# A change to a kernel

A Trainium2 kernel in Tile. Each change is traced through the code before it is run; then its result is given, and at the end why.

## The inputs

From the reference program:

~~~python
D_MODEL = 1024
BATCH = 1
SEQ = 512
DEPTH = 1
ATT_HEADS = 16
ATT_KV_HEADS = 2
ATT_HEAD_DIM = 64
WINDOW = 128
ATT_BLOCK = 128
ROPE_THETA = 10000.0
ML_HEADS = 4
ML_DQK = 128
ML_DV = 256
ML_CHUNK = 64
CONV_WIDTH = 4
MEM_LEN = 256
X_HEADS = 4
X_HEAD_DIM = D_MODEL // X_HEADS
N_GROUPS = 8
EXPERTS_PER_GROUP = 8
N_EXPERTS = N_GROUPS * EXPERTS_PER_GROUP
TOP_K = 2
D_EXPERT = 256
MOE_BLOCK = 128
ALPHA = (2 * DEPTH) ** 0.25
BETA = (8 * DEPTH) ** -0.25
LN_EPS = 1e-5
RMS_EPS = 1e-6
ATT_Q_W = ATT_HEADS * ATT_HEAD_DIM
ATT_KV_W = ATT_KV_HEADS * ATT_HEAD_DIM
ML_QK_W = ML_HEADS * ML_DQK
ML_V_W = ML_HEADS * ML_DV
IN_WIDTHS = (ATT_Q_W, ATT_KV_W, ATT_KV_W, ML_QK_W, ML_QK_W, ML_V_W, ML_V_W, ML_HEADS, ML_HEADS, D_MODEL, D_MODEL)
IN_WIDTH = ATT_Q_W + 2 * ATT_KV_W + 2 * ML_QK_W + 2 * ML_V_W + 2 * ML_HEADS + 2 * D_MODEL
kernel_name = 'hybrid_swa_mlstm_hmoe_deepnorm'
_first_inputs = setup_inputs
~~~

The reference program's inputs, by name, type and shape:

~~~text
x: float32 [1, 512, 1024]
mem: float32 [1, 256, 1024]
positions: int32 [1, 512]
w_in: float32 [1, 1024, 6408]
attn_sinks: float32 [1, 16]
conv_w: float32 [1, 4, 1024]
conv_b: float32 [1, 1024]
b_igate: float32 [1, 4]
b_fgate: float32 [1, 4]
ml_norm_g: float32 [1, 1024]
w_att_branch: float32 [1, 1024, 1024]
w_ml_branch: float32 [1, 1024, 1024]
w_mix_out: float32 [1, 1024, 1024]
ln1_g: float32 [1, 1024]
ln1_b: float32 [1, 1024]
w_xq: float32 [1, 1024, 1024]
w_xkv: float32 [1, 1024, 2048]
w_xo: float32 [1, 1024, 1024]
ln2_g: float32 [1, 1024]
ln2_b: float32 [1, 1024]
w_router_group: float32 [1, 1024, 8]
b_router_group: float32 [1, 8]
w_router_expert: float32 [1, 1024, 64]
b_router_expert: float32 [1, 64]
w_gate: float32 [1, 64, 1024, 256]
w_up: float32 [1, 64, 1024, 256]
w_down: float32 [1, 64, 256, 1024]
ln3_g: float32 [1, 1024]
ln3_b: float32 [1, 1024]
~~~

## The kernel

This version passes the check below. Parts that the changes do not touch are left out, as marked.

~~~python
import math
from contextlib import ExitStack
import numpy as np
import concourse.bass as bass
import concourse.tile as tile
from concourse import mybir
from concourse._compat import with_exitstack
F32 = mybir.dt.float32
F32R = mybir.dt.float32r
BF16 = mybir.dt.bfloat16
I32 = mybir.dt.int32
U32 = mybir.dt.uint32
AF = mybir.ActivationFunctionType
ALU = mybir.AluOpType
AX = mybir.AxisListType
PSUM = bass.MemoryType.PSUM
P = 128
D = 1024
S = 512
NT = S // P
NK = D // P
MEM = 256
ALPHA = 2.0 ** 0.25
LN_EPS = 1e-5
RMS_EPS = 1e-6
NEG = -1.0e30
# ... lines 27 to 38 stand in the diff
    res, pos = {}, 0
    for c in cols:
        res[c] = list(range(pos, pos + COLS[c][0]))
        pos += COLS[c][0]
    assert pos == NE
    return [res[c] for c in range(NMAIN)]
OFF = dict(aq=0, ak=1024, av=1152, mq=1280, mk=1792, mv=2304, mo=3328, mi=4352, mf=4356, ga=4360, gm=5384)
@with_exitstack
def tile_layer(ctx, tc, x, mem, positions, w_in, attn_sinks, conv_w, conv_b, b_igate, b_fgate, ml_norm_g,
               w_att_branch, w_ml_branch, w_mix_out, ln1_g, ln1_b, w_xq, w_xkv, w_xo, ln2_g, ln2_b,
               w_router_group, b_router_group, w_router_expert, b_router_expert, w_gate, w_up, w_down,
               ln3_g, ln3_b, invf, places, out, taps=None, stop_after=None):
    nc = tc.nc
    V, A, G, T = nc.vector, nc.scalar, nc.gpsimd, nc.tensor
    x = x[0]
    mem = mem[0]
    out = out[0]
    (w_in, attn_sinks, conv_w, conv_b, b_igate, b_fgate, ml_norm_g, w_att_branch, w_ml_branch, w_mix_out,
     ln1_g, ln1_b, w_xq, w_xkv, w_xo, ln2_g, ln2_b, w_router_group, b_router_group, w_router_expert,
     b_router_expert, w_gate, w_up, w_down, ln3_g, ln3_b) = [a[0] for a in (
         w_in, attn_sinks, conv_w, conv_b, b_igate, b_fgate, ml_norm_g, w_att_branch, w_ml_branch, w_mix_out,
         ln1_g, ln1_b, w_xq, w_xkv, w_xo, ln2_g, ln2_b, w_router_group, b_router_group, w_router_expert,
         b_router_expert, w_gate, w_up, w_down, ln3_g, ln3_b)]
    def tap(name, ap):
        if taps is not None and name in taps:
# ... lines 64 to 66 left out
    const = ctx.enter_context(tc.tile_pool(name="const", bufs=1))
    keep = ctx.enter_context(tc.tile_pool(name="keep", bufs=1))
    ident = const.tile([P, P], F32, name="ident")
    G.memset(ident, 0.0)
    G.affine_select(out=ident, in_=ident, pattern=[[-1, P]], compare_op=ALU.not_equal, fill=1.0, base=0,
                    channel_multiplier=1)
    def rsqrt_cols(dst, src, n):
        G.tensor_tensor(dst, src, pow_h.to_broadcast([P, n]) if n > 1 else pow_h, ALU.pow)
    class LayerNorm:
        def __init__(self, pool, r, g_bc, b_bc, name, eps=LN_EPS):
# ... lines 77 to 79 left out
        def stats(self, c):
            V.bn_stats(self.st[:, c, :], self.r[:, c * 512:(c + 1) * 512])
        def scales(self):
            pool, name = self.pool, self.name
            mv = self.mv = pool.tile([P, 2], F32, name=f"ln_mv{name}", tag="ln_mv", bufs=4)
            V.bn_aggr(mv, self.st)
            ve = pool.tile([P, 1], F32, name=f"ln_ve{name}", tag="ln_ve")
            V.tensor_scalar(ve, mv[:, 1:2], self.eps, None, op0=ALU.add)
            self.rs = pool.tile([P, 1], F32, name=f"ln_rs{name}", tag="ln_rs", bufs=4)
            rsqrt_cols(self.rs, ve, 1)
            self.nb = pool.tile([P, 1], F32, name=f"ln_nb{name}", tag="ln_nb", bufs=4)
            V.scalar_tensor_tensor(self.nb, mv[:, 0:1], -1.0, self.rs, op0=ALU.mult, op1=ALU.mult)
        def rows(self, on="vg"):
            r = self.r
            if on == "g":
                A.activation(r, r, AF.Identity, bias=self.nb, scale=self.rs)
                for c in (slice(0, 512), slice(512, 1024)):
# ... lines 97 to 99 left out
            h0, h1_ = slice(0, 640), slice(640, 1024)
            A.activation(r[:, h0], r[:, h0], AF.Identity, bias=self.nb, scale=self.rs)
            A.activation(r[:, h1_], r[:, h1_], AF.Identity, bias=self.nb, scale=self.rs)
# ... lines 103 to 109 left out
    wslots = []
    wpools = ctx.enter_context(ExitStack())
    def open_slots(n):
        pool = wpools.enter_context(tc.tile_pool(name=f"wp{len(wslots)}", bufs=1, side="right", reuse_waits="tile"))
        for i in range(n):
            wslots.append((pool, f"ws{len(wslots)}"))
    class WeightStream:
        def __init__(self, order):
            self.order, self.next, self.tiles, self.total = order, 0, {}, None
        def slot(self):
            pos, what = self.order[self.next]
            pool, tag = wslots[self.next % (self.total or len(wslots))]
            self.next += 1
            return pos, what, pool.tile([P, 2048], F32, name=f"w{what}{pos}", tag=tag), self.expert(pos)
        def ahead(self, upto):
            last = len(self.order) - COLS[-1][0]
            while self.next < min(upto, last):
                pos, what, t, e = self.slot()
                if what == 'd':
                    nc.sync.dma_start(t, w_down[e].rearrange("(p k) f -> p (k f)", k=2))
                    v = t.rearrange("p (k f) -> p k f", k=2)
                else:
                    src = w_gate if what == 'g' else w_up
                    nc.sync.dma_start(t, src[e].rearrange("(p k) f -> p (k f)", k=NK))
                    v = t.rearrange("p (k f) -> p k f", k=NK)
                self.tiles[(pos, what)] = v
            if upto >= len(self.order) and self.next == last:
                todo = []
                while self.next < len(self.order):
                    pos, what, t, e = self.slot()
# ... lines 140 to 148 stand in the diff
    order = [(p_, what) for c in (0, 1) for what in 'gu' for p_ in col_pos[c]]
    order += [(p_, 'd') for c in (0, 1) for p_ in col_pos[c]]
    order += [(p_, what) for ps_ in col_pos[2:] for what in 'gud' for p_ in ps_]
    wstream = WeightStream(order)
    wstream.expert = lambda pos: pos
    BIGN = 4112
    strm = ctx.enter_context(tc.tile_pool(name="strm", bufs=2))
    poolY = ctx.enter_context(tc.tile_pool(name="bigY", bufs=2))
    poolH = ctx.enter_context(tc.tile_pool(name="bigH", bufs=1))
    pa = ctx.enter_context(ExitStack())
    psA = pa.enter_context(tc.tile_pool(name="psA", bufs=4, space=PSUM))
    psB = pa.enter_context(tc.tile_pool(name="psB", bufs=4, space=PSUM))
    stack1 = pa.enter_context(ExitStack())
    poolP = stack1.enter_context(tc.tile_pool(name="bigP", bufs=5))
    def bigtile(pool, name, dt=F32, cols=4096):
        t = pool.tile([P, BIGN], dt, name=name, tag="big")
        return t[:, :cols]
    def kview(t):
        return t.rearrange("p (k n) -> p k n", k=NK)
    scope = ExitStack()
    pa.enter_context(scope)
    work = scope.enter_context(tc.tile_pool(name="work_a", bufs=2))
# ... lines 171 to 173 left out
    def wchunk(w_ap, k0, nk, segs, res=None):
# ... lines 175 to 183 left out
        if res is None:
# ... lines 185 to 190 left out
        A.copy(hi, raw)
        (G if i % 4 == 3 else V).tensor_tensor(lo, raw, hi.bitcast(F32), ALU.subtract)
        return hi, lo
    def mm3(ps, sh, sl, mh, ml, first, last):
        T.matmul(ps, lhsT=sh, rhs=mh, start=first, stop=False)
        T.matmul(ps, lhsT=sh, rhs=ml, start=False, stop=False)
        T.matmul(ps, lhsT=sl, rhs=mh, start=False, stop=last)
    def split(hi, lo, src, scale=None, on=V):
        if scale is None:
            A.copy(hi, src)
            on.tensor_tensor(lo, src, hi.bitcast(F32), ALU.subtract)
        else:
            A.activation(hi, src, AF.Copy, scale=scale)
            V.scalar_tensor_tensor(lo, src, scale, hi.bitcast(F32), op0=ALU.mult, op1=ALU.subtract)
# ... lines 205 to 256 left out
    def step(gen, n):
        for _ in range(n):
            if next(gen, 0) is StopIteration:
# ... lines 260 to 262 left out
    def transposed(src, dst, t, nk=NK, name=""):
        for c in range(nk // 4):
            pt = psB.tile([P, 4, P], F32, name=f"tr{name}{t}{c}", tag="psB")
            for j in range(4):
                k = 4 * c + j
                T.transpose(pt[:, j, :], src[:, k * P:(k + 1) * P], ident)
            dst(c, pt)
    def split_to(hT, lT, t):
        def f(c, pt):
            split(hT[:, 4 * c:4 * c + 4, t * P:(t + 1) * P], lT[:, 4 * c:4 * c + 4, t * P:(t + 1) * P], pt)
        return f
    for t in range(NT):
        xin = work.tile([P, D], F32, name=f"xin{t}", tag="w4", bufs=4)
# ... lines 276 to 279 left out
    def mtile(n, shape=None):
        v = misc[:, mo_[0]:mo_[0] + n]
        mo_[0] += n
        return v if shape is None else v.rearrange(shape[0], **shape[1])
# ... lines 284 to 315 left out
    A.activation(sin_t.rearrange("p t n -> p (t n)"), ang2, AF.Sin)
    V.scalar_tensor_tensor(kk_, ang2, -1.0, ang2, op0=ALU.mult, op1=ALU.max)
    V.tensor_scalar(kk_, kk_, -1.0, math.pi / 2, op0=ALU.mult, op1=ALU.add)
    A.activation(cos_t.rearrange("p t n -> p (t n)"), kk_, AF.Sin)
    def rope(dst, src, t, nh, name):
        c = cos_t[:, t:t + 1, :].to_broadcast([P, nh, 32])
        s = sin_t[:, t:t + 1, :].to_broadcast([P, nh, 32])
        tt = work.tile([P, 4, 8, 32], F32, name=f"rp{name}", tag="w4", bufs=4)[:, :, :nh]
        V.tensor_tensor(tt[:, 0], src[:, :, 0:32], c, ALU.mult)
        V.tensor_tensor(tt[:, 1], src[:, :, 32:64], s, ALU.mult)
        V.tensor_tensor(tt[:, 2], src[:, :, 32:64], c, ALU.mult)
        V.tensor_tensor(tt[:, 3], src[:, :, 0:32], s, ALU.mult)
        G.tensor_tensor(dst[:, :, 0:32], tt[:, 0], tt[:, 1], ALU.subtract)
# ... lines 329 to 337 left out
    qss = [blkq[:, (2 + i) * D:(3 + i) * D].rearrange("p (h a d) -> p h a d", h=8, a=2) for i in range(2)]
    def kv_consume(b, t, ps):
        kr = work.tile([P, 2, 64], F32, name=f"kr{t}", tag="w1", bufs=2)
        rope(kr, ps[:, 0:P].rearrange("p (h d) -> p h d", h=2), t, 2, f"k{t}")
        ks = blkq[:, (2 + t % 2) * D:(2 + t % 2) * D + 512].rearrange("p (a g i d) -> p a g i d", a=2, g=2, i=2)
        for i in range(2):
            A.copy(ks[:, 0, :, i, :], kr)
        for i in range(2):
            V.tensor_tensor(ks[:, 1, :, i, :], kr, ks[:, 0, :, i, :].bitcast(F32), ALU.subtract)
        A.copy(v_sb[:, t, :], ps[:, P:2 * P])
        V.tensor_tensor(gt[:, t, :], ps[:, 2 * P:2 * P + 8], bif, ALU.add)
        pk = psB.tile([P, S], F32, name=f"pk{t}", tag="psB")
        for i in range(4):
            T.transpose(pk[:, i * P:(i + 1) * P], ks.bitcast(F32)[:, i // 2, i % 2].rearrange("p a d -> p (a d)"), ident)
        A.copy(kT[:, :, :, t * P:(t + 1) * P], pk.rearrange("p (a g n) -> p a g n", a=2, g=2))
    with nc.allow_non_contiguous_dma(reason="eight gate columns"):
        run(proj_tok(w_in, [[(OFF['ak'], 256), (OFF['mi'], 8)]], xTh, xTl, range(NT), kv_consume, "kv"))
    def q_consume(b, t, ps):
# ... lines 356 to 358 left out
        split(qs[:, :, 0, :], qs[:, :, 1, :], qr)
        for c in range(2):
            pq = psB.tile([P, 4, P], F32, name=f"pq{b}_{t}{c}", tag="psB")
            for j in range(4):
                T.transpose(pq[:, j, :], qs.bitcast(F32)[:, 4 * c + j].rearrange("p a d -> p (a d)"), ident)
            k = 4 * b + 2 * c
            A.copy(atTh[:, k:k + 2, t * P:(t + 1) * P], pq[:, 0:2])
# ... lines 366 to 373 left out
    def mlstm_gates():
# ... lines 375 to 381 left out
        A.activation(e_, e_, AF.Exp)
        V.tensor_scalar(z_, e_, 2.0, None, op0=ALU.add)
# ... lines 384 to 391 left out
        V.scalar_tensor_tensor(lf, f, 0.0, e_, op0=ALU.min, op1=ALU.subtract)
# ... lines 393 to 400 left out
        V.tensor_tensor(acol, gt[:, :, 0:4], F_, ALU.subtract)
        pa_ = psB.tile([P, S], F32, name="pa_", tag="psB")
        for t in range(NT):
            T.transpose(pa_[:4, t * P:(t + 1) * P], acol[:, t, :], ident)
# ... lines 405 to 407 left out
        V.tensor_tensor_scan(Mx, ar, ar, 0.0, op0=ALU.max, op1=ALU.max)
        Mx2 = work.tile([36, S], F32R, name="Mx2", bufs=1)
        G.memset(Mx2.bitcast(F32), 0.0)
        A.copy(Mx2[0:4], Mx)
        V.tensor_tensor(Mx2[32:36], Mx, Mx2[0:4].bitcast(F32), ALU.subtract)
        pm_ = psB.tile([P, 512], F32, name="pmc", tag="psB")[:, :16].rearrange("p (t h) -> p t h", t=NT)
        for t in range(NT):
            T.transpose(pm_[:, t, :], Mx[:, t * P:(t + 1) * P], ident[:4, :4])
        em = work.tile(sh, F32, name="em", bufs=1)
        V.tensor_tensor(em, F_, pm_, ALU.add)
        A.activation(em, em, AF.Exp, scale=-1.0)
# ... lines 419 to 430 left out
    def conv_gen():
        for m in range(8):
# ... lines 433 to 435 left out
            A.copy(pad[:, 3:S + 3], ps)
# ... lines 437 to 441 left out
    def mv_consume(b, t, ps):
        A.copy(v1[:, t, 2 * b:2 * b + 2, 0:256], ps.rearrange("p (h e) -> p h e", h=2))
# ... lines 444 to 449 left out
    def att_scores(n, g, hq):
# ... lines 451 to 453 left out
        hs = slice(8 * g + 4 * hq, 8 * g + 4 * hq + 4)
# ... lines 455 to 471 left out
        V.tensor_tensor(es, sink_bc[:, hs], mx, ALU.subtract)
        den = work.tile([P, 4], F32, name=f"den{nm}", tag="den")
        for h in range(4):
            A.activation(sm[:, h, k0:], sm[:, h, k0:], AF.Exp, bias=nm_[:, h:h + 1], scale=0.125,
                         accum_out=den[:, h:h + 1])
        A.activation(es, es, AF.Exp)
# ... lines 478 to 482 left out
    def att_values(n, g, hq, sm):
# ... lines 484 to 487 left out
        for c in range(nkt):
            pt = psB.tile([P, 2, 2, P], F32, name=f"pt{nm}{c}", tag="psB")
            for j in range(2):
                for i in range(2):
                    T.transpose(pt[:, j, i, :], sm[:, 2 * i + j, k0 + c * P:k0 + (c + 1) * P], ident)
# ... lines 493 to 499 left out
        ks = slice(4 * g + 2 * hq, 4 * g + 2 * hq + 2)
        split(atTh[:, ks, n * P:(n + 1) * P], atTl[:, ks, n * P:(n + 1) * P], av.rearrange("p (i n) -> p i n", i=2))
# ... lines 502 to 505 left out
    for i, it in enumerate(its):
        sm = att_scores(*it)
        step(f1, 1)
        if prev is not None:
# ... lines 510 to 516 left out
    A.activation(qk, qk, AF.Silu)
    tap("qk", qk)
    y1 = kview(bigtile(poolH, "y1"))
    def branch(w_ap, gate, zh, zl, consume, name):
        for m in range(NK):
            pg = feat_tile(w_in, OFF[gate] + m * P, xTh, xTl, S, f"g{name}{m}")
            s = work.tile([P, S], F32, name=f"sg{name}{m}", tag="w2", bufs=5)
            A.activation(s, pg, AF.Sigmoid)
            yield
            pb = feat_tile(w_ap, m * P, zh, zl, S, f"b{name}{m}")
            consume(m, s, pb)
            yield
    def a_consume(m, s, pb):
        V.tensor_tensor(y1[:, m, :], s, pb, ALU.mult)
# ... lines 531 to 545 left out
    def mlstm_core():
        for h in range(4):
# ... lines 548 to 553 left out
            for i in range(NT):
                A.activation(W[:, WO[i]:WO[i] + P], dg[:, i, :], AF.Exp, bias=acol[:, i, h:h + 1], scale=-1.0)
                if i < NT - 1:
                    A.activation(W[:, WO[i] + P:WO[i] + S - i * P], pm[:, (i + 1) * P:], AF.Exp,
                                 bias=acol[:, i, h:h + 1], scale=-1.0)
# ... lines 559 to 564 left out
            for t in range(NT):
# ... lines 566 to 572 left out
                A.activation(scr, pn[:, :256], AF.Square, accum_out=ssq[:, t, h:h + 1])
# ... lines 574 to 588 left out
    V.tensor_scalar(ssq, ssq, RMS_EPS, None, op0=ALU.add)
    rsm = work.tile([P, NT, 4], F32, name="rsm", bufs=1)
    rsqrt_cols(rsm.rearrange("p t h -> p (t h)"), ssq.rearrange("p t h -> p (t h)"), 16)
# ... lines 592 to 594 left out
    def mo_consume(b, t, ps):
        s = work.tile([P, S], F32, name=f"so{b}{t}", tag="w2", bufs=5)
        A.activation(s, ps, AF.Sigmoid)
# ... lines 598 to 602 left out
        def dst(c, pt):
            for j in range(4):
                k = 4 * b + j
                split(hmTh[:, k, t * P:(t + 1) * P], hmTl[:, k, t * P:(t + 1) * P], pt[:, j, :], gn[:, k:k + 1])
# ... lines 607 to 611 left out
    def m_consume(m, s, pb):
        V.tensor_tensor(s, s, pb, ALU.mult)
        V.tensor_tensor(y1[:, m, :], y1[:, m, :], s, ALU.add)
        split(yTh[:, m, :], yTl[:, m, :], y1[:, m, :])
# ... lines 616 to 619 left out
    small = ctx.enter_context(tc.tile_pool(name="small", bufs=2, reuse_waits="tile"))
    pool2a = ctx.enter_context(tc.tile_pool(name="big2a", bufs=2, reuse_waits="tile"))
    stack2b = pa.enter_context(ExitStack())
    pool2b = stack2b.enter_context(tc.tile_pool(name="big2b", bufs=2, reuse_waits="tile"))
    pa.enter_context(scope)
    work = scope.enter_context(tc.tile_pool(name="work_x", bufs=2, reuse_waits="tile"))
    def bcast(vec, name):
        t = work.tile([P, D], F32, name=name, tag=name, bufs=1)
        nc.scalar.dma_start(t, row(vec).to_broadcast([P, D]))
# ... lines 629 to 641 left out
    def mix_consume(b, t, ps):
        if b == 0:
            lns[t] = LayerNorm(small, h1[:, t, :], gbc1, bbc1, f"1{t}")
            xres[t] = work.tile([P, D], F32, name=f"xres{t}", tag="w4q", bufs=4)
            nc.sync.dma_start(xres[t], x[t * P:(t + 1) * P, :])
        cs = slice(b * 512, (b + 1) * 512)
        V.scalar_tensor_tensor(h1[:, t, cs], xres[t][:, cs], ALPHA, ps, op0=ALU.mult, op1=ALU.add)
        lns[t].stats(b)
# ... lines 650 to 655 left out
    with tc.tile_pool(name="wres1", bufs=2, side="right", reuse_waits="tile") as wres:
# ... lines 657 to 661 left out
        for t in range(2):
            mi_ = work.tile([P, D], F32, name=f"min{t}", tag="w4q", bufs=4)
# ... lines 664 to 671 left out
    def vx_consume(b, t, ps):
        split(*(a[:, t, b * 512:(b + 1) * 512] for a in vx), ps)
    gen = proj_tok(w_xkv, [[(D, 512)], [(D + 512, 512)]], mTh, mTl, (0, 1), vx_consume, "vx")
# ... lines 675 to 690 left out
    for m in range(NK):
        ps = feat_tile(w_xkv, m * P, mTh, mTl, MEM, f"kx{m}")
        split(kx[0][:, m, :], kx[1][:, m, :], ps)
    scope.close()
    pa.enter_context(scope)
    work = scope.enter_context(tc.tile_pool(name="work_y", bufs=2, reuse_waits="tile"))
    oTh = kview(bigtile(pool2a, "oTh", F32R))
    oTl = kview(bigtile(pool2a, "oTl", F32R))
    def x_queries(h):
        qx = [work.tile([P, 2, S], F32R, name=f"qx{a}{h}", tag=f"qx{a}") for a in "hl"]
        for c in range(2):
            ps = feat_tile(w_xq, (2 * h + c) * P, h1Th, h1Tl, S, f"qx{h}{c}")
            split(qx[0][:, c, :], qx[1][:, c, :], ps)
        return qx
    def x_probs(h, qx):
        exs = []
        for t in range(NT):
# ... lines 708 to 715 left out
            A.activation(ex, ps, AF.Exp, bias=nmx, scale=0.0625, accum_out=dx)
# ... lines 717 to 720 left out
    def x_values(h, exs):
        pTx = [work.tile([P, 2, S], F32R, name=f"pTx{a}{h}", tag=f"pTx{a}") for a in "hl"]
        for c in range(2):
            ptr = psB.tile([P, S], F32, name=f"ptx{h}_{c}", tag="psB")
            for t in range(NT):
                T.transpose(ptr[:, t * P:(t + 1) * P], exs[t][:, c * P:(c + 1) * P], ident)
            split(pTx[0][:, c, :], pTx[1][:, c, :], ptr)
        for e in range(2):
# ... lines 729 to 731 left out
            split(oTh[:, 2 * h + e, :], oTl[:, 2 * h + e, :], po)
# ... lines 733 to 741 left out
    stack2c = pa.enter_context(ExitStack())
    wres = stack2c.enter_context(tc.tile_pool(name="wres2", bufs=2, reuse_waits="tile"))
    h2 = h1
    class Arena:
        def __init__(self, pool, name):
            self.t, self.o = bigtile(pool, name, cols=4112), 0
        def tile(self, shape, dt=F32, name=None, at=None, **_):
            n = int(np.prod(shape[1:]))
            w = n if dt != BF16 else -(-n // 2)
            o = self.o if at is None else at
            v = self.t[:shape[0], o:o + w]
            if at is None:
                self.o += w + w % 2
            assert max(self.o, o + w) <= 4112, (name, o, w)
            if dt != F32:
                v = v.bitcast(dt)[:, :n]
            if len(shape) > 2:
                names = "abcd"[:len(shape) - 1]
                v = v.rearrange(f"p ({' '.join(names)}) -> p {' '.join(names)}", **dict(zip(names, shape[1:])))
            return v
# ... lines 762 to 777 left out
    eye64 = ident[:NE, :NE]
    rT2 = [lnw.tile([P, NK, P], name=f"rT{i}") for i in range(2)]
    gbc2, bbc2 = lnw.tile([P, D], name="gbc2"), lnw.tile([P, D], name="bbc2")
# ... lines 781 to 800 left out
    def rows_T(t):
        r = h2[:, t, :]
        rT = rT2[t % 2]
        for c in range(2):
            pt = psB.tile([P, 4, P], F32, name=f"tr2{t}{c}", tag="psB")
            for j in range(4):
                k = 4 * c + j
                T.transpose(pt[:, j, :], r[:, k * P:(k + 1) * P], ident)
            A.copy(rT[:, 4 * c:4 * c + 4, :], pt)
    def route(t):
# ... lines 811 to 815 left out
        V.scalar_tensor_tensor(lc, csum, ln.nb, br, op0=ALU.mult, op1=ALU.add)
        lg = small.tile([P, 72], F32, name=f"lg{t}", tag="lg", bufs=4)
        V.scalar_tensor_tensor(lg, pr, ln.rs, lc, op0=ALU.mult, op1=ALU.add)
# ... lines 819 to 840 left out
    def route_weights(t):
# ... lines 842 to 846 left out
        A.activation(eg, lg[:, 0:8], AF.Exp, bias=ngm, accum_out=sg)
        dlt = small.tile([P, 1], F32, name=f"dlt{t}", tag="dlt")
        V.tensor_tensor(dlt, e8[:, 1:2], e8[:, 0:1], ALU.subtract)
        A.activation(dlt, dlt, AF.Exp)
        dn = small.tile([P, 1], F32, name=f"dn{t}", tag="dn")
        V.scalar_tensor_tensor(dn, dlt, 1.0, sg, op0=ALU.add, op1=ALU.mult)
# ... lines 853 to 855 left out
    def xo_consume(b, t, ps):
        if b == 0:
            lns2[t] = LayerNorm(small, h2[:, t, :], gbc2, bbc2, f"2{t}")
        cs = slice(b * 512, (b + 1) * 512)
        V.scalar_tensor_tensor(h2[:, t, cs], h1[:, t, cs], ALPHA, ps, op0=ALU.mult, op1=ALU.add)
        lns2[t].stats(b)
    ordered = pa.enter_context(ExitStack())
    ordered.enter_context(tc.manual_schedule(engines={mybir.EngineType.SP, mybir.EngineType.PE, mybir.EngineType.Pool}))
    gen = proj_tm(w_xo, oTh, oTl, wres, xo_consume, "2")
    for i in range(4):
        step(gen, 4)
        if i == 2:
            nc.sync.dma_start(gbc2, row(ln2_g).to_broadcast([P, D]))
            nc.sync.dma_start(bbc2, row(ln2_b).to_broadcast([P, D]))
        wstream.ahead(i)
    router_weights()
    step(gen, 1)
    wstream.ahead(len(wslots))
# ... lines 874 to 888 left out
    def onehot(src, first, name):
        g = strm.tile([P, 1056], F32R, name=f"G{name}", tag="wr", bufs=4)[:, :1024].rearrange("p (t n) -> p t n", t=NT)
        if first is None:
            sq = src
        else:
            sq = small.tile([P, NT, 2], F32, name=f"sq{name}", tag="sq")
            V.tensor_scalar(sq, src, first, None, op0=ALU.add)
# ... lines 896 to 900 left out
    def norm(t):
        A.activation(h2[:, t, :], h2[:, t, :], AF.Identity, bias=lns2[t].nb, scale=lns2[t].rs)
# ... lines 903 to 921 left out
    wstream.ahead(len(wslots))
# ... lines 923 to 932 left out
    def h2_split(t, on):
        A.copy(h2h[:, t, :], h2[:, t, :])
        n = 512 if on is V else 256
        for o in range(0, D, n):
            on.tensor_tensor(h2l[:, t, o:o + n], h2[:, t, o:o + n], h2h[:, t, o:o + n].bitcast(F32), ALU.subtract)
# ... lines 938 to 955 left out
    def to_XT(XT, px, c):
        for j in range(2):
# ... lines 958 to 960 left out
            else:
                A.activation(XT[:, k, :], px[:, j, :], AF.Identity, scale=gbk[:, 0, k:k + 1], bias=gbk[:, 1, k:k + 1])
    for c in range(4):
        to_XT(XTs[0], px0[c], c)
    for t in range(NT):
        for o in range(0, D, 256):
# ... lines 967 to 982 left out
    hbs = [work.tile([P, 256], name=f"hb{i}") for i in range(2)]
    hTs = [work.tile([P, 2, P], name=f"hT{i}") for i in range(2)]
    n = [0]
    used = [0]
    def hidden(XT, o, parts, tag, pool, mid={}):
        n[0] += 1
        pu = pool[0].tile([P, 512], F32, name=f"pu_{tag}", tag=pool[1])
        for u, what in enumerate('gu'):
            for k in range(NK):
                for sl, w in parts:
                    T.matmul(pu[sl, u * 256:(u + 1) * 256], lhsT=XT[:, k, o + sl.start:o + sl.stop], rhs=w[what][:, k, :],
# ... lines 994 to 996 left out
        hb = hbs[n[0] % 2]
        A.activation(hb, pu[:, 0:256], AF.Silu)
        V.tensor_tensor(hb, hb, pu[:, 256:512], ALU.mult)
        return hb
    class W:
        def __init__(self, pos):
            self.pos = pos
        def __getitem__(self, what):
            return wstream.get(self.pos, what)
    def parts_of(c):
        ne, cap = COLS[c]
        return [(slice(cap * i, cap * (i + 1)), W(p_)) for i, p_ in enumerate(col_pos[c])]
    def hidden_of(c, pool, mid={}):
        hb = hidden(XTs[c // 2 % 2], 128 * (c % 2), parts_of(c), f"{c}", pool, mid)
        used[0] += 2 * COLS[c][0]
        return hb
    wstream.total = len(wslots)
    ecache = {}
    def expert_of(pos):
        if pos not in ecache:
            ecache[pos] = pos if pos < NST else nc.values_load(eid_i[0:1, pos:pos + 1], engines=[mybir.EngineType.SP],
                                                               min_val=0, max_val=NE - 1)
        return ecache[pos]
    wstream.expert = expert_of
    V.tensor_copy(cntb, pcn[:, 0:NE])
    V.scalar_tensor_tensor(key, cntb, 64.0, ctab, op0=ALU.mult, op1=ALU.add)
# ... lines 1023 to 1026 left out
        T.matmul(ppos, lhsT=onesb[:NE, :], rhs=Gm, start=True, stop=True)
# ... lines 1028 to 1045 left out
    def next_pair(q, pool):
        if q >= NMAIN // 2:
            return iter(())
        return gather(onehot(gslot, -256.0 * q, f"{q}"), XTs[q % 2], f"{q}", pool)
    def down(hb, parts, i, tag, pool_h, pool_d):
        ph = pool_h[0].tile([P, 512], F32, name=f"ph_{tag}", tag=pool_h[1])[:, :2 * P].rearrange("p (k n) -> p k n", k=2)
        hv_ = hb.rearrange("s (p k) -> s k p", k=2)
        for k in range(2):
            T.transpose(ph[:, k, :], hv_[:, k, :], ident)
        hT = hTs[i]
        V.tensor_copy(hT, ph)
        for nh in range(2):
            pd = pool_d[0].tile([P, 512], F32, name=f"pd_{tag}{nh}", tag=pool_d[1])
            for k in range(2):
                for sl, w in parts:
                    T.matmul(pd[sl, :], lhsT=hT[:, k, sl], rhs=w['d'][:, k, nh * 512:(nh + 1) * 512], start=(k == 0),
                             stop=(k == 1))
            yield pd
    def scaled(pds, tok, wcol, tag):
        yh = strm.tile([P, 1056], F32R, name=f"yh{tag}", tag="wh", bufs=2)[:, :D]
        yl = strm.tile([P, 1056], F32R, name=f"yl{tag}", tag="wl", bufs=2)[:, :D]
        oh = strm.tile([P, 1056], F32R, name=f"oh{tag}", tag="wr", bufs=4)[:, :S]
        V.tensor_scalar(oh, iota_f, tok, None, op0=ALU.is_equal)
        for nh, pd in enumerate(pds):
            ns = slice(nh * 512, (nh + 1) * 512)
            split(yh[:, ns], yl[:, ns], pd, wcol)
        return yh, yl, oh
    hb0 = hidden_of(0, (psA, "psA"), {(0, 3): places_, (0, 7): places_of_experts})
    wstream.ahead(used[0] + len(wslots))
    hb1 = hidden_of(1, (psA, "psA"))
    wstream.ahead(used[0] + len(wslots))
# ... lines 1077 to 1080 left out
    V.tensor_tensor(exc, cntb, kb[:, 1, :], ALU.subtract)
    V.tensor_scalar(nov, exc, 0.0, None, op0=ALU.is_gt)
# ... lines 1083 to 1086 left out
    V.tensor_tensor_scan(ovend, nov, nov, 0.0, op0=ALU.add, op1=ALU.bypass)
    V.tensor_tensor(ovst, ovend, nov, ALU.subtract)
    dk = kb[:, 2, :]
    V.tensor_scalar(dk, ovst, 128.0, 128.0 * NMAIN, op0=ALU.mult, op1=ALU.add)
    V.tensor_tensor(dk, dk, kb[:, 1, :], ALU.subtract)
    V.tensor_tensor(dk, dk, kb[:, 0, :], ALU.subtract)
# ... lines 1093 to 1103 left out
    pds01 = [list(down(hb, parts_of(c), c, f"{c}", (psB, "psB"), (psA, "psA"))) for c, hb in enumerate((hb0, hb1))]
    used[0] += COLS[0][0] + COLS[1][0]
    wstream.ahead(used[0] + len(wslots))
# ... lines 1107 to 1122 left out
        V.tensor_tensor(CV[:, k::2, 1, :], CV[:, k::2, 0, :], rowid.rearrange("p (t o) -> p t o", o=1).to_broadcast([P, NT, NCOL]),
                        ALU.mult)
    V.tensor_tensor(CV[:, :, 0, :], CV[:, :, 0, :], per8(wflat, NCOL), ALU.mult)
    V.tensor_tensor(R, iota8(P), per8(cs_[:, 1], P), ALU.is_equal)
    for i in range(8):
        T.matmul(ptab[:, :2 * NCOL], lhsT=R[:, i, :], rhs=CV[:, i].rearrange("p a c -> p (a c)"), start=(i == 0), stop=(i == 7))
    wtab = keep.tile([P, NCOL], F32, name="wtab")
    tokf = keep.tile([P, NCOL], F32, name="tokf")
    V.tensor_scalar(wtab, ptab[:, 0:NCOL], 1.0 / ALPHA, None, op0=ALU.mult)
    V.tensor_scalar(tokf, ptab[:, NCOL:2 * NCOL], BIGIDX, None, op0=ALU.add)
    ys01 = [scaled(pds01[c], tokf[:, c:c + 1], wtab[:, c:c + 1], f"{c}") for c in range(2)]
    inb = exc
    ovc = work.tile([P, 1], F32, name="ovc")
    V.scalar_tensor_tensor(inb, ovst, iota_p, iota_f[:, :NE], op0=ALU.is_le, op1=ALU.mult)
    V.tensor_scalar(ovst, ovend, iota_p, None, op0=ALU.is_gt)
    V.tensor_tensor_reduce(scr64[:, 0], inb, ovst, 1.0, 0.0, op0=ALU.mult, op1=ALU.add, accum_out=ovc)
    poe = psB.tile([P, 512], F32, name="poe", tag="psB")
    T.transpose(poe[:1, 0:P], ovc, ident)
    ovi = keep.tile([1, 33], I32, name="ovi")
    V.tensor_copy(ovi[:, 0:32], poe[:1, 0:32])
    V.tensor_copy(ovi[:, 32:33], ovend[0:1, NE - 1:NE])
    tap("ovi", ovi)
    ordered.close()
# ... lines 1146 to 1156 stand in the diff
            combine(*scaled(pds, tok, wcol, tag), tag)
        def combine(yh, yl, oh, tag):
            for t in range(NT):
                for nh in range(2):
                    ns = slice(nh * 512, (nh + 1) * 512)
                    pc = psC.tile([P, 512], F32, name=f"pc_{tag}{t}{nh}", tag="psC")
                    T.matmul(pc, lhsT=oh[:, t * P:(t + 1) * P], rhs=yh[:, ns], start=True, stop=False)
                    T.matmul(pc, lhsT=oh[:, t * P:(t + 1) * P], rhs=yl[:, ns], start=False, stop=True)
                    V.tensor_tensor(acc[:, t, ns], acc[:, t, ns], pc, ALU.add)
        def overflow():
            off = keep.tile([P, 1], F32, name="off")
            V.memset(off, -128.0 * NMAIN)
            nov_r = nc.values_load(ovi[0:1, 32:33], min_val=0, max_val=NOV)
            with tc.For_i(0, nov_r, 1) as ib:
                e_r = nc.values_load(ovi[0:1, bass.ds(ib, 1)], engines=[mybir.EngineType.SP], min_val=0, max_val=NE - 1)
                wc = keep.tile([P, 2], F32, name="wc")
                V.tensor_copy(wc[:, 0:1], wtab[:, bass.ds(ib + NMAIN, 1)])
                V.tensor_copy(wc[:, 1:2], tokf[:, bass.ds(ib + NMAIN, 1)])
                w = {}
                for i, what in enumerate('gud'):
                    pool, tag = wslots[(wstream.next + i) % wstream.total]
                    t = pool.tile([P, 2048], F32, name=f"wov{what}", tag=tag)
                    kk = 2 if what == 'd' else NK
                    nc.sync.dma_start(t, {'g': w_gate, 'u': w_up, 'd': w_down}[what][e_r].rearrange("(p k) f -> p (k f)", k=kk))
                    w[what] = t.rearrange("p (k f) -> p k f", k=kk)
                parts = [(slice(0, 128), w)]
                run(gather(onehot(gslot, off, "ov"), XTs[0], "ov", (psX, "psX")))
                outputs(hidden(XTs[0], 0, parts, "ov", (psU, "psU")), wc[:, 1:2], wc[:, 0:1], parts, 0, "ov")
                V.tensor_scalar(off, off, -128.0, None, op0=ALU.add)
# ... lines 1186 to 1194 stand in the diff
            wstream.ahead(used[0] + len(wslots) - (c == COV))
            if c == 2:
# ... lines 1197 to 1204 stand in the diff
            outputs_of(c, hb)
            if c == NMAIN - 2:
                for o in range(0, 2 * D, 512):
                    pg = psX.tile([P, 512], F32, name=f"pg{o}", tag="psX")
                    T.matmul(pg, lhsT=ones[0:1, :], rhs=gb3[0:1, o:o + 512], start=True, stop=True)
                    A.copy(gb3[:, o:o + 512], pg)
            if c == COV:
                wstream.ahead(used[0] + len(wslots) - 3)
# ... lines 1213 to 1285 stand in the diff
        'w_router_group', 'b_router_group', 'w_router_expert', 'b_router_expert', 'w_gate', 'w_up', 'w_down',
        'ln3_g', 'ln3_b']
_OUTS = [((1, 512, 1024), 'float32')]
def _inv_freq():
    return (np.float32(10000.0) ** (-np.arange(32, dtype=np.float32) / np.float32(32))).astype(np.float32).reshape(1, 32)
def _places():
    first, slots = [0] * NE, [0] * NE
    for c, ps in enumerate(_col_places()):
        for i, p in enumerate(ps):
            first[p], slots[p] = 128 * c + COLS[c][1] * i, COLS[c][1]
    bias = [(NST - e) * 131072 if e < NST else -e for e in range(NE)]
    return np.array([first, slots, bias], np.float32)
def _consts():
    return {'inv_freq': _inv_freq(), 'places': _places()}
def kernel(**inputs):
    import concourse.bacc as _bacc
    import concourse.tile as _tile
    from concourse.bass_utils import run_bass_kernel_spmd as _run
    nc = _bacc.Bacc("TRN2", target_bir_lowering=False, num_devices=1)
    arrays, args = {}, []
    consts = _consts()
    for name in _INS + list(consts):
        a = consts[name] if name in consts else np.ascontiguousarray(inputs[name])
# ... lines 1309 to 1317 left out
~~~

## The check

Each version is built for the chip and then run in the instruction-level simulator with its race detector on. The run must end, and the outputs must be finite and agree with the reference within bounds. A version can fail by a data race, a semaphore race, a deadlock, NaN or inf, wrong values, a read of memory that it has not written, or a refusal by the build. The simulator fills memory that was never written with NaN and refuses most reads of bytes that still belong to an earlier tile. Tile gives a tile its slot at its first write; tiles of one tag take their slots in the order in which the code first writes them, while other ready work may be reordered; a deadlock over slots is found when the kernel is built. The race detector takes semaphore waits and drains, with what follows from them, as order. Queue order serves between TensorE's matmuls and transposes, except in the row-tile case below; on another engine it does not order a compute instruction's write after an earlier compute instruction's read, whatever the distance. It also counts as data races, when nothing orders them, two engines on one PSUM bank and 32-partition quadrant, reads included; two matmuls from different row tiles of one tiling mode into one bank and quadrant; and two Pool instructions in which different Q7 cores both read or both write the same 16 partitions, the cores being counted from each operand's start partition. A wait on an engine's compute instruction covers its earlier compute instructions. Most reads of SBUF or PSUM bytes last written under another tensor's name are refused, padding included.

## Change 1, to the kernel above

~~~diff
--- before.py
+++ after.py
@@ -27,12 +27,13 @@
 BIGIDX = 4096.0
 NE = 64
 NST = 4
-COLS = [(2, 64)] * 2 + [(4, 32), (1, 128)] * 2 + [(4, 32), (2, 64)] * 7 + [(4, 32)] * 2
+COLS = [(2, 64)] * 2 + [(4, 32)] * 2 + [(4, 32), (1, 128)] * 2 + [(4, 32), (2, 64)] * 6 + [(2, 64), (4, 32)]
 NMAIN = len(COLS)
 COV = NMAIN - 5
 NOV = 32
 NCOL = NMAIN + NOV
 HP = 100
+LASTD = [(0, 512), (512, 256), (768, 256)]
 NSLOT = 10
 def _col_places():
     cols = sorted(range(NMAIN), key=lambda c: (0 if 2 * c < NST else 1, -COLS[c][1], c))
@@ -140,9 +141,9 @@
                     v = t.rearrange("p (k f) -> p k f", k=2)
                     self.tiles[(pos, what)] = v
                     todo.append((v, w_down[e].rearrange("(p k) f -> p k f", k=2)))
-                for o in range(0, D, 512):
+                for o, n in LASTD:
                     for v, src in todo:
-                        nc.sync.dma_start(v[:, :, o:o + 512], src[:, :, o:o + 512])
+                        nc.sync.dma_start(v[:, :, o:o + n], src[:, :, o:o + n])
         def get(self, pos, what):
             return self.tiles[(pos, what)]
     col_pos = _col_places()
@@ -1146,11 +1147,11 @@
     pa.close()
     acc = h2
     gb3 = XTs[1].rearrange("p k n -> p (k n)")
+    psU = ctx.enter_context(tc.tile_pool(name="psU", bufs=1, space=PSUM, side="right", reuse_waits="tile"))
+    psH = ctx.enter_context(tc.tile_pool(name="psH", bufs=1, space=PSUM, side="right", reuse_waits="tile"))
     with ExitStack() as pb:
         psC = pb.enter_context(tc.tile_pool(name="psC", bufs=2, space=PSUM, reuse_waits="tile"))
         psD = pb.enter_context(tc.tile_pool(name="psD", bufs=2, space=PSUM, reuse_waits="tile"))
-        psU = pb.enter_context(tc.tile_pool(name="psU", bufs=1, space=PSUM, reuse_waits="tile"))
-        psH = pb.enter_context(tc.tile_pool(name="psH", bufs=1, space=PSUM, reuse_waits="tile"))
         psX = pb.enter_context(tc.tile_pool(name="psX", bufs=2, space=PSUM, reuse_waits="tile"))
         def outputs(hb, tok, wcol, parts, i, tag):
             pds = down(hb, parts, i, tag, (psH, "psH"), (psD, "psD"))
@@ -1186,9 +1187,9 @@
         def outputs_of(c, hb):
             outputs(hb, tokf[:, c:c + 1], wtab[:, c:c + 1], parts_of(c), c % 2, f"{c}")
             used[0] += COLS[c][0]
-        for c in range(2, NMAIN):
+        for c in range(2, NMAIN - 1):
             if c == NMAIN - 2:
-                pb.enter_context(tc.manual_schedule(engines={mybir.EngineType.PE}))
+                ctx.enter_context(tc.manual_schedule(engines={mybir.EngineType.PE}))
             if c % 2 == 0:
                 gen = next_pair(c // 2 + 1, (psX, "psX"))
             hb = hidden_of(c, (psU, "psU"))
@@ -1197,8 +1198,6 @@
                 for i in range(2):
                     combine(*ys01[i], f"{i}")
             step(gen, 2)
-            if c == NMAIN - 1:
-                break
             if c == NMAIN - 3:
                 nc.scalar.dma_start(gb3[0:1, 0:D], row(ln3_g))
                 nc.scalar.dma_start(gb3[0:1, D:2 * D], row(ln3_b))
@@ -1213,73 +1212,91 @@
                 overflow()
             wstream.ahead(used[0] + len(wslots))
     c = NMAIN - 1
-    ctx.enter_context(tc.manual_schedule(engines={mybir.EngineType.PE}))
     psL = ctx.enter_context(tc.tile_pool(name="psL", bufs=6, space=PSUM, reuse_waits="tile"))
-    psP = ctx.enter_context(tc.tile_pool(name="psP", bufs=2, space=PSUM, reuse_waits="tile"))
     st3, mv3 = small.tile([P, NT, 2, 6], F32, name="st3"), small.tile([P, NT, 2], F32, name="mv3")
     ve3, rs3, nb3 = [small.tile([P, NT], F32, name=n) for n in ("ve3", "rs3", "nb3")]
-    pcs3 = {}
-    def scales2(t):
-        ts = slice(t, t + 2)
-        for i in range(t, t + 2):
-            V.bn_aggr(mv3[:, i, :], st3[:, i])
-        V.tensor_scalar(ve3[:, ts], mv3[:, ts, 1], LN_EPS / ALPHA ** 2, None, op0=ALU.add)
-        rsqrt_cols(rs3[:, ts], ve3[:, ts], 2)
-        V.scalar_tensor_tensor(nb3[:, ts], mv3[:, ts, 0], -1.0, rs3[:, ts], op0=ALU.mult, op1=ALU.mult)
-    def rows_in(t, nh):
-        pcs3[t, nh] = psL.tile([P, 512], F32, name=f"pc_l{t}{nh}", tag="psL")
-        T.matmul(pcs3[t, nh], lhsT=ident, rhs=acc[:, t, nh * 512:(nh + 1) * 512], start=True, stop=False)
+    zs = {}
+    def half(nh):
+        return slice(nh * 512, (nh + 1) * 512)
+    for nh in range(2):
+        for t in range(3):
+            zs[t, nh] = psL.tile([P, 512], F32, name=f"pc_l{t}{nh}", tag="psL")
+            T.matmul(zs[t, nh], lhsT=ident, rhs=acc[:, t, half(nh)], start=True, stop=False)
+    hb = hidden_of(c, (psU, "psU"))
+    wstream.ahead(used[0] + len(wslots))
     yh = strm.tile([P, 1056], F32R, name="yh_l", tag="wh", bufs=2)[:, :D]
     yl = strm.tile([P, 1056], F32R, name="yl_l", tag="wl", bufs=2)[:, :D]
     oh = strm.tile([P, 1056], F32R, name="oh_l", tag="wr", bufs=4)[:, :S]
     V.tensor_scalar(oh, iota_f, tokf[:, c:c + 1], None, op0=ALU.is_equal)
-    rows_in(0, 0)
-    rows_in(1, 0)
-    ph = psP.tile([P, 512], F32, name="ph_l", tag="psP")[:, :2 * P].rearrange("p (k n) -> p k n", k=2)
+    ph = psH.tile([P, 512], F32, name="ph_l", tag="psH")[:, :2 * P].rearrange("p (k n) -> p k n", k=2)
     hbv = hb.rearrange("s (p k) -> s k p", k=2)
     for k in range(2):
         T.transpose(ph[:, k, :], hbv[:, k, :], ident)
     hT = hTs[c % 2]
     V.tensor_copy(hT, ph)
-    rows_in(2, 0)
-    for nh in range(2):
-        ns = slice(nh * 512, (nh + 1) * 512)
-        pd = psP.tile([P, 512], F32, name=f"pd_l{nh}", tag="psP")
+    ctx.enter_context(tc.manual_schedule(engines={mybir.EngineType.DVE}))
+    def down_part(pd, o, n):
         for k in range(2):
             for sl, w in parts_of(c):
-                T.matmul(pd[sl, :], lhsT=hT[:, k, sl], rhs=w['d'][:, k, ns], start=(k == 0), stop=(k == 1))
-        split(yh[:, ns], yl[:, ns], pd, wtab[:, c:c + 1])
-        if nh == 0:
-            rows_in(0, 1)
-            rows_in(1, 1)
-        else:
-            rows_in(2, 1)
-        for t in range(NT):
-            if t == 3:
-                pcs3[t, nh] = psP.tile([P, 512], F32, name=f"pc_l{t}{nh}", tag="psP")
-            pc = pcs3[t, nh]
-            T.matmul(pc, lhsT=oh[:, t * P:(t + 1) * P], rhs=yh[:, ns], start=(t == 3), stop=False)
-            T.matmul(pc, lhsT=oh[:, t * P:(t + 1) * P], rhs=yl[:, ns], start=False, stop=True)
-            if t == 3:
-                V.tensor_tensor(acc[:, t, ns], acc[:, t, ns], pc, ALU.add)
-                V.bn_stats(st3[:, t, nh, :], acc[:, t, ns])
-                pcs3[t, nh] = acc[:, t, ns]
-            else:
-                V.bn_stats(st3[:, t, nh, :], pc)
-            if nh == 1 and t % 2 == 1:
-                scales2(t - 1)
+                T.matmul(pd[sl, :], lhsT=hT[:, k, sl], rhs=w['d'][:, k, o:o + n], start=(k == 0), stop=(k == 1))
+        split(yh[:, o:o + n], yl[:, o:o + n], pd, wtab[:, c:c + 1])
+    def combine_part(z, o, n, ts, first, last):
+        for y in (yh, yl):
+            for t in ts:
+                T.matmul(z[t][:, o % 512:o % 512 + n], lhsT=oh[:, t * P:(t + 1) * P], rhs=y[:, o:o + n],
+                         start=first and y is yh, stop=last and y is yl)
+    def stats(t, nh):
+        V.bn_stats(st3[:, t, nh, :], zs[t, nh])
+        if nh == 1:
+            V.bn_aggr(mv3[:, t, :], st3[:, t])
+    def add_last(nh, z):
+        V.tensor_tensor(acc[:, 3, half(nh)], acc[:, 3, half(nh)], z, ALU.add)
+        zs[3, nh] = acc[:, 3, half(nh)]
+    def rsqrt2(t):
+        V.tensor_scalar(ve3[:, t:t + 2], mv3[:, t:t + 2, 1], LN_EPS / ALPHA ** 2, None, op0=ALU.add)
+        rsqrt_cols(rs3[:, t:t + 2], ve3[:, t:t + 2], 2)
+    def shift2(t):
+        V.scalar_tensor_tensor(nb3[:, t:t + 2], mv3[:, t:t + 2, 0], -1.0, rs3[:, t:t + 2], op0=ALU.mult, op1=ALU.mult)
+    (o0, n0), (o1, n1), (o2, n2) = LASTD
+    z0, z1 = [{t: zs[t, nh] for t in range(3)} for nh in range(2)]
+    pd0 = psH.tile([P, 512], F32, name="pd_l0", tag="psH")
+    down_part(pd0, o0, n0)
+    pd1 = psU.tile([P, 512], F32, name="pd_l1", tag="psU")
+    down_part(pd1[:, :n1], o1, n1)
+    combine_part(z0, o0, n0, range(3), False, True)
+    z0[3] = psH.tile([P, 512], F32, name="pc_l30", tag="psH")
+    combine_part(z0, o0, n0, [3], True, True)
+    for t in range(3):
+        stats(t, 0)
+    down_part(pd1[:, n1:n1 + n2], o2, n2)
+    combine_part(z1, o1, n1, range(3), False, False)
+    add_last(0, z0[3])
+    stats(3, 0)
+    z1[3] = psH.tile([P, 512], F32, name="pc_l31", tag="psH")
+    combine_part(z1, o1, n1, [3], True, False)
+    combine_part(z1, o2, n2, range(4), False, True)
+    stats(0, 1)
+    stats(1, 1)
+    rsqrt2(0)
+    add_last(1, z1[3])
+    shift2(0)
+    stats(2, 1)
+    stats(3, 1)
+    rsqrt2(2)
     g3, b3 = gb3[:, 0:D], gb3[:, D:2 * D]
     for t, nh, on in ((0, 0, "g"), (0, 1, "g"), (1, 0, "g"), (1, 1, "v"), (2, 0, "g"), (3, 0, "g"), (2, 1, "v"), (3, 1, "v")):
-        ns = slice(nh * 512, (nh + 1) * 512)
+        ns = half(nh)
         o = acc[:, t, ns]
         mean, rs, nb = mv3[:, t, 0:1], rs3[:, t:t + 1], nb3[:, t:t + 1]
         if on == "v":
-            V.scalar_tensor_tensor(o, pcs3[t, nh], mean, g3[:, ns], op0=ALU.subtract, op1=ALU.mult)
+            V.scalar_tensor_tensor(o, zs[t, nh], mean, g3[:, ns], op0=ALU.subtract, op1=ALU.mult)
             V.scalar_tensor_tensor(o, o, rs, b3[:, ns], op0=ALU.mult, op1=ALU.add)
         else:
-            A.activation(o, pcs3[t, nh], AF.Identity, bias=nb, scale=rs)
+            A.activation(o, zs[t, nh], AF.Identity, bias=nb, scale=rs)
             V.tensor_tensor(o, o, g3[:, ns], ALU.mult)
             G.tensor_tensor(o, o, b3[:, ns], ALU.add)
+        if (t, nh) == (0, 0):
+            shift2(2)
         nc.sync.dma_start(out[t * P:(t + 1) * P, ns], o)
 _INS = ['x', 'mem', 'positions', 'w_in', 'attn_sinks', 'conv_w', 'conv_b', 'b_igate', 'b_fgate', 'ml_norm_g',
         'w_att_branch', 'w_ml_branch', 'w_mix_out', 'ln1_g', 'ln1_b', 'w_xq', 'w_xkv', 'w_xo', 'ln2_g', 'ln2_b',
~~~

### Trace

1. Hunks in diff order.
 - `COLS` is reordered and `LASTD = [(0, 512), (512, 256), (768, 256)]` is new: column order, `col_pos`, `order`, places.
 - `ahead`: the last down weights come in three column pieces instead of two.
 - `psU` and `psH` move from `pb` to `ctx` with `side="right"`: one PSUM bank each.
 - The loop stops before c = 21, its PE manual schedule goes to `ctx`, and the `break` goes.
 - The tail is rewritten: `psP` goes; `ph_l`, `pd_l0`, `pc_l30`, `pc_l31` share tag psH; `pd_l1` uses psU; six `psL` tiles; a DVE manual schedule; statistics are reordered.

2. Does `COLS` still cover 64 experts in 22 columns? Before: 2 + 4 + 14 + 2 = 22 columns, 4 + 10 + 42 + 8 = 64 experts. After: 2 + 2 + 4 + 12 + 2 = 22 columns, 4 + 8 + 10 + 36 + 6 = 64 experts. By capacity there are still two 128s, seven 64s after columns 0 and 1, and eleven 32s, so `assert pos == NE` holds and each position keeps its capacity. `_places()` derives the slots from the same lists. Columns 0 and 1 still hold positions 0..3, so the first 12 entries of `order` are unchanged.

3. Weight counts, with n slots. At c = 2, `used[0]` is 4 + 4 + 2 + 2 = 12; the hidden part needs entries 12..19 and 12 + n were requested. At c = 3 it is 24, needing 24..31. The widest column still has four experts, so the need beyond `used` stays 8. `COV` is 17, an odd column of the run `[(4, 32), (2, 64)] * 6` (columns 8..19), hence (2, 64) as before. From U there, after hidden the request is U + 4 + n - 1 = U + 3 + n; after outputs it is U + 6 + n - 3, the same. The three overflow slots hold entries U + 3 .. U + 5, already consumed.

4. Column 20 is now (2, 64) with entries 174..179; column 21 is (4, 32) with 180..191. `last = 192 - 4 = 188`. At the end of c = 20, `ahead(180 + n)` covers 180..187. After `hidden_of(21)`, `used[0]` is 188 and `ahead(188 + n)` takes the todo branch if it was not taken already. Slots 188 - n onward hold consumed entries. The pieces 0..512, 512..768, 768..1024 cover all 1024 columns, so no weight byte is left unfilled.

5. Is `gb3`, an alias of `XTs[1]`, overwritten while needed? Column 21 reads `XTs[21 // 2 % 2]` = `XTs[0]`. At c = 18 pair 10 is gathered to `XTs[0]`; at c = 20 `next_pair(11)` is empty since 11 >= 11. The `gb3` DMA comes at c = 19 after that column's hidden part, the last reader of `XTs[1]`. The two `step` calls that column 21 lost would have stepped an empty generator, so no gather is missing.

6. PSUM space. In the loop: psU 1 + psH 1 + psC 2 + psD 2 + psX 2 = 8 banks. In the tail: psL 6 + psU 1 + psH 1 = 8. `pa.close()` precedes the new pools, and `pb` closes before `psL`. That fits exactly.

7. Can the slots deadlock under PE order plus DVE order? PE: six identity matmuls, hidden 21, `ph_l` transposes, `pd_l0`, `pd_l1` first part, z0 combine, `pc_l30`, `pd_l1` second part, z1 piece 1 for t 0..2, `pc_l31` piece 1, z1 piece 2. DVE: `hT`, lo of part 0, lo of part 1, three `stats(t, 0)`, lo of part 2, `add_last(0)`, `stats(3, 0)`, then the rest.
 - `pd_l0` needs `ph_l` read by `V.tensor_copy(hT, ph)`, which is earlier.
 - `pd_l1` needs `pu` read by the hb product, earlier.
 - `pc_l30` needs both reads of `pd_l0`: lo of part 0, which needs `pd_l0`, `yh` and `wtab`.
 - `pc_l31` needs `add_last(0)`; that follows lo of part 2 on DVE, which needs `pd_l1` part 2, earlier on PE.
 - `add_last(1)` needs z1 piece 2, last on PE; no PE work follows it.
 Every edge points backward, so no cycle forms.

8. Does `down_part(pd1[:, n1:n1 + n2], o2, n2)` collide with the split still reading the first half of the same bank? ACT reads `pd1[:, :256]`, and DVE reads it after `hi`. Both accesses are to the one tile `pd_l1`, and Tile serializes same-bank pairs of two engines within a tensor, so PE waits for both. Its `start=(k == 0)` clears bits on the bank and not data, as the Trainium skill's PSUM page states; the first half is complete anyway. Each expert writes its own 32-partition quadrant with K = 128, so no row tiles differ.

9. `pc_l31`: piece 1 writes columns 0..255 with `start=True` for yh, then yl adds. Piece 2 writes columns 256..511 with `first=False`. Are those columns added onto `pc_l30` leftovers? The PSUM page says a first_mm clears the bits over the whole 2 KiB bank on the quadrants written. With M = 128 all four are covered, so yh overwrites at 256..511 and yl then adds. Values are right, and all 512 columns are written before `add_last(1)`.

10. The psL groups: each bank gets the identity matmul with start over 512 columns, then only start=False. z0 adds 0..511; z1 adds `o % 512` = 0 for 512 and 256 for 768. Interleaving t is across banks, so no group clears another. Columns 0..255 of z1 receive no `stop=True`, only piece 2's columns of the same bank do; the same page says last_mm has no observable effect on hardware.

11. Does the identity matmul read an `acc` lacking column 20? `combine` for c = 20 wrote it earlier in program order, so Tile adds the wait; `acc` is later overwritten by output rows after that read, also tracked. Row 3 goes through `add_last`, reading and writing `acc[:, 3, half(nh)]`.

12. Statistics: `bn_aggr` for t runs at nh = 1, after `stats(t, 0)` for all four t. `rsqrt2(0)` follows `stats(1, 1)`, and `shift2(0)` comes after it. `rsqrt2(2)` follows `stats(3, 1)`. `shift2(2)` is written during output row (0, 0), before the first ACT use of `nb` for t = 2. Row (1, 1) on DVE needs `rs3` and `mv3` only. `ve3`, `rs3`, `nb3` column pairs 0..1 and 2..3 are disjoint.

13. ACT reading a psL bank against DVE's `bn_stats` of it: ACT's bias `nb3` comes from a DVE instruction later than those statistics, so that wait covers them. DVE-read rows (1, 1) and (2, 1) have no ACT reader of their bank.

14. Nested contexts: PE manual scheduling now opens while `pb` is open and lasts past it, and a DVE one opens inside it. Whether the builder merges, replaces or refuses nested ones is not printed. If the inner one replaced PE order, dependencies and tag order would still hold the results, since accumulating writes to a tile are tracked.

15. Weighing: nothing printed yields a failure. The riskiest access is the second write into `pd_l1`'s bank, closed by same-bank serialization within one tile; next is the half-bank accumulation in `pc_l31`, closed by the whole-bank clear. The residual risk is the nested manual schedule and right-side PSUM pools. The forecast is a pass.

Verdict before the run: it passes the check (chance of passing: 77 in 100).

### Result

The version passed the check.

## Why change 1 passed

A near version deadlocked:

~~~text
DeadlockException: Deadlock detected!
Tile wovd_9879 (needed by I-9850, BassTileLoopBlock from kernel.py::1170) is waiting for a slot of tag 'ws0' of pool 'wp0' (bufs=1); all of that tag's slots are held by wg52_9571.
If the tiles on a line above must be live at the same time, raise bufs= for their tag or give some of them another tag.
  line 1314, in kernel: with _tile.TileContext(nc) as tc:
~~~

From that version to this one (the hunks that bear on the fault; 7 others are left out):

~~~diff
--- before.py
+++ after.py
@@ -28,5 +28,5 @@
 NE = 64
 NST = 4
-COLS = [(2, 64)] * 2 + [(4, 32), (2, 64)] * 6 + [(4, 32), (1, 128)] * 2 + [(4, 32), (2, 64)] + [(4, 32)] * 2
+COLS = [(2, 64)] * 2 + [(4, 32)] * 2 + [(4, 32), (1, 128)] * 2 + [(4, 32), (2, 64)] * 6 + [(2, 64), (4, 32)]
 NMAIN = len(COLS)
 COV = NMAIN - 5
~~~

The place most easily broken is the overflow block, which takes three weight slots from `wstream.next` while later columns' weights are already loaded. The reordered `COLS` keeps column 17 (`COV = NMAIN - 5`) a `(2, 64)` column. Let U be `used[0]` before that column and n `len(wslots)`. `wstream.ahead(used[0] + len(wslots) - (c == COV))` loads up to U + 3 + n, and the call with `- 3` asks for the same number. The overflow tiles therefore take the slots of entries U+3 to U+5: one u and both d of column 17, all read already.

In the near version column 17 is `(1, 128)` and has three entries. The first call loads up to U + 1 + n; the second asks only for U + n. The overflow tiles take the slots of U+1 (u), U+2 (d) and U+3, the first g of column 18. Column 18 is the ninth of the 32-row columns, so its positions start at 20 + 32 = 52. That is the message's pair: `wovd`, the third tile, waits for `wg52`, which is read only after the loop. U is 147 there, and U+3 = 150 fits `ws0` if n is 10; n is not printed.

The deciding rule, from the code and the message: with `bufs=1` a slot's holder must not have a read that can come only after its successor.

The trace in hindsight. The forecast was right. Step 3 decided it: it computed U + 3 + n twice and found U+3 to U+5 consumed.

Step 5, "The two `step` calls that column 21 lost": it lost one call, `step(gen, 2)`. Step 12, "needs `rs3` and `mv3` only": row (1, 1) also reads `zs`, `g3` and `b3`. Neither changes the outcome.

Step 14 rested on the unprinted meaning of nested manual schedules. The pass settles that the build takes them, and the right-side PSUM pools of step 6 too. Steps 8 to 10 follow the PSUM page; on a chip they are not run.

To carry over. When a column list is reordered under a slot ring with fixed offsets such as `- (c == COV)` and `- 3`, recompute at the column named by `COV` which entries the borrowed slots hold and whether each was read.
